# A change to a kernel

A Trainium2 kernel in Tile for eight cores. Each change is traced through the code before it is run; then its result is given, and at the end why.

## The inputs

From the reference program:

~~~python
D_MODEL = 2048
BATCH = 1
SEQ = 256
DEPTH = 1
N_META = 16
D_MIX = D_MODEL
D_SC = D_MIX // 2
D_CF = D_MIX - D_SC
SC_WIDTH = 3
CF_WIDTH = 31
D_IN = 3 * D_SC + 2 * D_CF
D_FF = 5632
FFN_RES_SCALE = 0.5
EPS = 1e-6
kernel_name = "hymba_parallel_shortconv_conformer_macaron"
_drawn_inputs = setup_float32
def setup_float32(seed: int = 0) -> dict:
    key = jax.random.key(0)
    ks = jax.random.split(key, 24)
    f32 = jnp.float32
    nrm = lambda k, shape, scale: (jax.random.normal(k, shape, f32) * scale).astype(f32)
    gain = lambda k, shape: 1.0 + 0.05 * jax.random.normal(k, shape, f32)
    L = DEPTH
    return {
        "x": jax.random.normal(ks[0], (BATCH, SEQ, D_MODEL), f32),
        "meta_tokens": nrm(ks[1], (N_META, D_MODEL), 1.0),
        "ffn1_norm": gain(ks[2], (L, D_MODEL)),
        "ffn1_w_gate": nrm(ks[3], (L, D_MODEL, D_FF), D_MODEL ** -0.5),
        "ffn1_w_up": nrm(ks[4], (L, D_MODEL, D_FF), D_MODEL ** -0.5),
        "ffn1_w_down": nrm(ks[5], (L, D_FF, D_MODEL), D_FF ** -0.5),
        "mix_norm": gain(ks[6], (L, D_MODEL)),
        "w_in": nrm(ks[7], (L, D_MODEL, D_IN), D_MODEL ** -0.5),
        "b_in": nrm(ks[8], (L, D_IN), 0.02),
        "conv_sc_w": nrm(ks[9], (L, SC_WIDTH, D_SC), SC_WIDTH ** -0.5),
        "conv_cf_w": nrm(ks[10], (L, CF_WIDTH, D_CF), CF_WIDTH ** -0.5),
        "conv_cf_b": nrm(ks[11], (L, D_CF), 0.02),
        "ln_cf_g": gain(ks[12], (L, D_CF)),
        "ln_cf_b": nrm(ks[13], (L, D_CF), 0.02),
        "w_out": nrm(ks[14], (L, D_MIX, D_MODEL), D_MIX ** -0.5),
        "ffn2_norm": gain(ks[15], (L, D_MODEL)),
        "ffn2_w_gate": nrm(ks[16], (L, D_MODEL, D_FF), D_MODEL ** -0.5),
        "ffn2_w_up": nrm(ks[17], (L, D_MODEL, D_FF), D_MODEL ** -0.5),
        "ffn2_w_down": nrm(ks[18], (L, D_FF, D_MODEL), D_FF ** -0.5),
        "final_norm": gain(ks[19], (D_MODEL,)),
    }
def setup_float32(seed=0):
    import zlib
    import numpy as np
    out = dict(_drawn_inputs(seed))
    spreads = {}
    factors = {'b_in': 2.828, 'conv_cf_b': 4.561, 'ln_cf_g': 2.959, 'ln_cf_b': 8.0, 'ffn2_norm': 3.503}
    for name, (base, spread) in spreads.items():
        noise = np.random.default_rng([zlib.crc32(name.encode()), seed]).standard_normal(out[name].shape)
        drawn = base * np.exp(spread * noise) if base else spread * noise
        out[name] = __import__('jax').numpy.asarray(drawn.astype(out[name].dtype))
    for name, factor in factors.items():
        out[name] = (out[name] * factor).astype(out[name].dtype)
    return out
def setup_inputs():
    return {k: jnp.asarray(v).astype(jnp.bfloat16) for k, v in setup_float32(0).items()}
~~~

## The kernel

This version passes the check below.

~~~python
from concourse import mybir
import concourse.bass as bass
import concourse.masks as masks
C = ("core_a", "core_b", "hbm")
G = [list(range(8))]
EPS = 1e-6
def input_shard_spec():
    col = (None, None, C)
    return {
        "x": col, "meta_tokens": (None, C), "ffn1_norm": (None, C),
        "ffn1_w_gate": col, "ffn1_w_up": col, "ffn1_w_down": col,
        "ffn2_w_gate": col, "ffn2_w_up": col, "ffn2_w_down": col,
        "w_out": col, "conv_sc_w": col, "conv_cf_w": col,
        "conv_cf_b": (None, C), "ln_cf_g": (None, C), "ln_cf_b": (None, C),
        "mix_norm": (None, C), "ffn2_norm": (None, C), "final_norm": (C,),
    }
def kernel(tc, ins, outs):
    nc = tc.nc
    bf = mybir.dt.bfloat16
    f32 = mybir.dt.float32
    AF = mybir.ActivationFunctionType
    OP = mybir.AluOpType
    ET = mybir.EngineType
    out = outs[0][:].flatten_outer_dims()
    T, TO, NM = 272, 256, 16
    V, A, P, PE, SP = nc.vector, nc.scalar, nc.gpsimd, nc.tensor, nc.sync
    ins = {k: v[:] for k, v in ins.items()}
    x = ins["x"][0]
    meta = ins["meta_tokens"]
    pid_s = nc.sync.partition_id()
    with (
        tc.sbuf_pool(name="sb", bufs=1) as sb,
        tc.sbuf_pool(name="tmp", bufs=2) as tmp,
        tc.psum_pool(name="pacc", bufs=5) as pacc,
        tc.psum_pool(name="ptp", bufs=1) as ptp,
        tc.psum_pool(name="pfin", bufs=2) as pfin,
    ):
        def st(shape, dt, name, tag=None):
            return sb.tile(shape, dt, name=name, tag=tag or name)
        def acc():
            return pacc.tile([128, 512], f32, name="acc")
        def tp(shape=(128, 512), dt=f32):
            return ptp.tile(list(shape), dt, name="tp")
        hA1 = [st([128, 8, T], bf, f"hA1_{j}") for j in range(6)]
        hA2 = [t[:, :, 0:TO] for t in hA1]
        xg1 = [st([128, 8, T], bf, f"xg1_{i}") for i in range(2)]
        xg2 = [t[:, :, 0:TO] for t in xg1]
        fin = [st([128, 8, 130], f32, f"fin_{i}") for i in range(2)]
        yA = [t[:, :, 0:TO // 2].bitcast(bf) for t in fin]
        stA = [st([128, 8, 4], f32, f"st_{i}") for i in range(4)]
        shared = [t[:] for t in hA1 + xg1 + fin + stA]
        with (
            tc.collective(replica_groups=G, shared_outs=shared, sems=27) as cc,
            tc.manual_schedule(engines={ET.PE, ET.SP, ET.DVE, ET.Activation, ET.Pool}),
        ):
            sems = list(cc.sems)
            def gather(dst, src, pattern="R p f -> S p R f"):
                s = sems.pop(0)
                inc = cc.remote_dma_broadcast_einops(dst, src, remote_sem=s, repeat=pattern)
                cc.wait_inc(s, inc, acquire=[dst])
            hist = []
            def dep(d, on):
                tc.add_manual_dep(
                    d.ins, on.ins.name,
                    mybir.DependencyInfo(mybir.DependencyClass.Sync, mybir.DependencyReason.DATA),
                    reason="pace")
            def wl(o, i, us=1.0, after=None):
                d = nc.sync.dma_start(out=o, in_=i)
                if after is not None:
                    dep(d, after)
                ahead = 0.0
                for prev, c in reversed(hist):
                    if ahead >= 2.4:
                        dep(d, prev)
                        break
                    ahead += c
                hist.append((d, us))
            xn = st([128, 2, 256], bf, "xn")
            xm = st([16, 256], bf, "xm")
            vA = st([2, 128], bf, "vA")
            vB = st([45, 128], bf, "vB")
            row = lambda n: ins[n].rearrange("o (k p) -> (o k) p", p=128)
            nc.sync.dma_start(out=xn[:], in_=x.rearrange("(t p) d -> p t d", p=128))
            nc.scalar.dma_start(out=vA[:], in_=row("ffn1_norm"))
            nc.scalar.dma_start(out=xm[:], in_=meta)
            def gu_load(pref, tagA):
                g = ins[pref + "_w_gate"][0].rearrange("(k p) f -> p k f", p=128)
                u = ins[pref + "_w_up"][0].rearrange("(k p) f -> p k f", p=128)
                gA = st([128, 16, 320], bf, pref + "gA", tagA + "g")
                uA = st([128, 16, 320], bf, pref + "uA", tagA + "u")
                gB = st([128, 16, 384], bf, pref + "gB", "gB") if pref == "ffn1" else None
                uB = st([128, 16, 384], bf, pref + "uB", "uB") if pref == "ffn1" else None
                return g, u, gA, uA, gB, uB
            W1 = gu_load("ffn1", "A1")
            def ldA(W, a, b, after=None):
                g, u, gA, uA, _, _ = W
                wl(gA[:, a:b], g[:, a:b, 0:320], 0.98, after)
                wl(uA[:, a:b], u[:, a:b, 0:320], 0.98, after)
            def ldB(W, a, b, after=None):
                g, u, _, _, gB, uB = W
                wl(gB[:, a:b], g[:, a:b, 320:704], 1.2, after)
                wl(uB[:, a:b], u[:, a:b, 320:704], 1.2, after)
            wl(W1[2][:, 0:2], W1[0][:, 0:2, 0:320], 0.5)
            wl(W1[2][:, 2:4], W1[0][:, 2:4, 0:320], 0.5)
            wl(W1[3][:, 0:4], W1[1][:, 0:4, 0:320], 0.98)
            mh = st([128, 4], f32, "mh")
            V.memset(mh[:], -0.5)
            jk = tmp.tile([128, 256], bf, name="jk")
            A.activation(jk[:, 0:4], mh[:], AF.Silu)
            A.dma_start(out=vB[0:2, :], in_=row("mix_norm"))
            A.dma_start(out=vB[2:4, :], in_=row("ffn2_norm"))
            A.dma_start(out=vB[9:40, :], in_=ins["conv_cf_w"][0])
            A.dma_start(out=vB[40:43, :], in_=ins["conv_sc_w"][0])
            A.dma_start(out=vB[43:44, :], in_=ins["ln_cf_g"])
            A.dma_start(out=vB[44:45, :], in_=ins["ln_cf_b"])
            bv = ins["b_in"].rearrange("o (g c) -> (o g) c", g=5)
            nc.sync.dma_start(out=vB[4:9, :], in_=bv[:, bass.ds(pid_s * 128, 128)])
            def down_load(pref):
                wd = ins[pref + "_w_down"][0].rearrange("(R f) c -> R f c", R=8)
                d = [st([128, 4, 256], bf, f"{pref}d0", "d0")]
                d += [st([128, 8, 256], bf, f"{pref}d{j + 1}", f"d{j + 1}") for j in range(5)]
                hv = wd[:, 0:64].rearrange("(k e) f c -> e f k c", e=2)
                wl(d[0][0:64], hv[0], 0.4)
                wl(d[0][64:128], hv[1], 0.4)
                for j in range(5):
                    v = wd[:, 64 + 128 * j:192 + 128 * j].rearrange("R p c -> p R c")
                    wl(d[j + 1][:, 0:4], v[:, 0:4], 0.8)
                    wl(d[j + 1][:, 4:8], v[:, 4:8], 0.8)
                return d
            idb = st([128, 128], bf, "idb")
            masks.make_identity(nc, idb[:])
            idf = st([128, 128], f32, "idf")
            masks.make_identity(nc, idf[:])
            onesf = st([128, 128], f32, "onesf")
            V.memset(onesf[:], 1.0)
            onesc = st([128, 1], bf, "onesc")
            V.memset(onesc[:], 1.0)
            onesb = st([1, 128], bf, "onesb")
            V.memset(onesb[:], 1.0)
            own = [st([128, 3], f32, f"own_{i}") for i in range(3)]
            for o in own:
                V.memset(o[:], 0.0)
            zp = st([128, 32 + T], bf, "zp")
            V.memset(zp[:, 0:32], 0.0)
            def powr(o):
                P.tensor_tensor(o, o, mh[:, 0:o.shape[1]], op=OP.pow)
            wz = st([128, T], bf, "wz")
            V.memset(wz[:], 0.0)
            wu = acc()
            def busy(n):
                for _ in range(n):
                    PE.matmul(wu[:, 0:T], wz[:, 0:128], wz[:], start=True, stop=True)
            busy(8)
            t = tp((128, 2), bf)
            PE.transpose(t[:], vA[:], idb[0:2, 0:2])
            g1c = st([128, 2], f32, "g1c")
            V.tensor_copy(g1c[:], t[:])
            xres = st([128, 2, T], f32, "xres")
            tt = []
            for i in range(2):
                t = pfin.tile([128, T], bf, name="pf")
                for h in range(2):
                    PE.transpose(t[:, 16 + 128 * h:144 + 128 * h], xn[:, h, i * 128:(i + 1) * 128], idb[:])
                PE.transpose(t[:, 0:16], xm[:, i * 128:(i + 1) * 128], idb[0:16, 0:16])
                xs = tmp.tile([128, T], bf, name="xs")
                last = V.tensor_scalar(xs[:], t[:], g1c[:, i:i + 1], None, op0=OP.mult)
                gather(xg1[i][:], xs[:])
                tt.append(t)
            busy(18)
            for h in range(2):
                A.activation(jk[:], xn[:, h, :], AF.Square, scale=2048 ** -0.5, accum_out=own[0][:, h:h + 1])
            A.activation(jk[0:16], xm[:], AF.Square, scale=2048 ** -0.5, accum_out=own[0][0:16, 2:3])
            V.tensor_scalar(own[0][:], own[0][:], EPS / 8, None, op0=OP.add)
            gather(stA[0][:, :, 0:3], own[0][:])
            wm1 = st([128, 16, 128], bf, "wmix1")
            wm2 = st([128, 16, 128], bf, "wmix2")
            def mixcopy(W, wm, a, b):
                V.tensor_copy(wm[:, a:b, 0:64], W[2][:, a:b, 0:64])
                V.tensor_copy(wm[:, a:b, 64:128], W[3][:, a:b, 0:64])
            vc = st([128, 45], f32, "vc")
            xresg = st([128, 2, T], f32, "xresg")
            hg = st([128, 2], f32, "hg")
            hb = st([128, 1], f32, "hb")
            id2 = st([128, 128], f32, "id2")
            dgc = st([128, 34, 128], bf, "dgc")
            def small_vectors():
                for i in range(2):
                    V.tensor_copy(xres[:, i, :], tt[i][:])
                t = tp((128, 45), bf)
                PE.transpose(t[:], vB[:], idb[0:45, 0:45])
                V.tensor_copy(vc[:], t[:])
                for i in range(2):
                    V.tensor_scalar(xresg[:, i, :], xres[:, i, :], vc[:, i:i + 1], None, op0=OP.mult)
                V.tensor_scalar(hg[:], vc[:, 0:2], 0.5, None, op0=OP.mult)
                V.tensor_scalar(hb[:], vc[:, 8:9], 0.5, None, op0=OP.mult)
                V.tensor_scalar(id2[:], idf[:], 2.0, None, op0=OP.mult)
                for k in range(16, 34):
                    A.activation(dgc[:, k, :], idb[:], AF.Copy, scale=vc[:, 9 + k:10 + k])
            wl(W1[2][:, 4:8], W1[0][:, 4:8, 0:320], 0.98)
            wl(W1[3][:, 4:8], W1[1][:, 4:8, 0:320], 0.98, last)
            for q in range(2, 4):
                ldA(W1, 4 * q, 4 * q + 4)
            for q in range(4):
                ldB(W1, 4 * q, 4 * q + 4)
            D1 = down_load("ffn1")
            Wi = st([128, 5, 2, 8, 128], bf, "Wi")
            wiv = ins["w_in"][0].rearrange("(r i p) (g c) -> p g i r c", i=2, p=128, g=5)
            def ldWi(order, after=None):
                for g, i in order:
                    wl(Wi[:, g, i], wiv[:, g, i, :, bass.ds(pid_s * 128, 128)], 1.46, after)
            ldWi(((3, 0), (4, 0), (3, 1)))
            bcf = st([1, 128], bf, "bcf")
            nc.sync.dma_start(out=bcf[:], in_=ins["conv_cf_b"])
            Wo = st([128, 16, 256], bf, "Wo")
            wov = ins["w_out"][0].rearrange("(k p) c -> p k c", p=128)
            W2 = gu_load("ffn2", "A2")
            CH = ((128, 0), (128, 128), (16, 256))
            CH2 = CH[:2]
            def stat_mm(t, src, chunks, m):
                for c in (0, 2, 1) if len(chunks) == 3 else (0, 1):
                    n, c0 = chunks[c]
                    PE.matmul(t[0:n, c:c + 1], src[:, m, c0:c0 + n], onesc[:], start=m == 0 and c == 0,
                              stop=m == 1 and c == 1)
            def stat_send(t, chunks, o, dst):
                si = V.tensor_scalar(o[:, 0:2], t[:, 0:2], EPS / 8, None, op0=OP.add)
                if len(chunks) > 2:
                    si = V.tensor_scalar(o[0:16, 2:3], t[0:16, 2:3], EPS / 8, None, op0=OP.add)
                nch = len(chunks)
                gather(dst[:, :, 0:nch], o[:, 0:nch])
                return si
            def stat_sum(src, chunks, name):
                nch = len(chunks)
                rr = tmp.tile([128, 4], f32, name="rr")
                V.reduce_sum(rr[:, 0:nch], src[:, :, 0:nch].rearrange("p r c -> p c r"), axis=mybir.AxisListType.X)
                powr(rr[:, 0:nch])
                t = tp()
                n_all = sum(n for n, _ in chunks)
                for c, (n, c0) in enumerate(chunks):
                    dg = st([128, 128], f32, f"{name}dg{c}", f"dg{c}")
                    V.tensor_scalar(dg[0:n, 0:n], idf[0:n, 0:n], rr[0:n, c:c + 1], None, op0=OP.mult)
                    PE.matmul(t[:, c0:c0 + n], onesf[0:n, :], dg[0:n, 0:n], start=True, stop=True)
                rb = st([128, n_all], f32, name, "rb")
                V.tensor_copy(rb[:], t[:, 0:n_all])
                return rb
            def silu(o, v):
                A.activation(o, v, AF.Silu)
            def half_out(a, rb, n, hA):
                tg = tmp.tile([128, T], f32, name="tg")
                V.tensor_tensor(tg[0:64, 0:n], a[0:64, 0:n], rb[0:64, 0:n], op=OP.mult)
                tu = tmp.tile([128, T], bf, name="tu")
                V.tensor_tensor(tu[0:64, 0:n], a[64:128, 0:n], rb[64:128, 0:n], op=OP.mult)
                sg = tmp.tile([128, T], bf, name="sg")
                silu(sg[0:64, 0:n], tg[0:64, 0:n])
                hh = tmp.tile([128, T], bf, name="hh")
                V.tensor_tensor(hh[0:64, 0:n], sg[0:64, 0:n], tu[0:64, 0:n], op=OP.mult)
                gather(hA[0][0:64], hh[0:64, 0:n])
            def half_move(hA):
                V.tensor_copy(hA[0][64:128, 0:8:2, :], hA[0][0:64, 1:8:2, :])
            def pair_out(ag, au, rb, n, dst):
                tg = tmp.tile([128, T], f32, name="tg")
                V.tensor_tensor(tg[:, 0:n], ag[:, 0:n], rb[:, 0:n], op=OP.mult)
                tu = tmp.tile([128, T], bf, name="tu")
                V.tensor_tensor(tu[:, 0:n], au[:, 0:n], rb[:, 0:n], op=OP.mult)
                sg = tmp.tile([128, T], bf, name="sg")
                silu(sg[:, 0:n], tg[:, 0:n])
                hh = tmp.tile([128, T], bf, name="hh")
                V.tensor_tensor(hh[:, 0:n], sg[:, 0:n], tu[:, 0:n], op=OP.mult)
                gather(dst[:], hh[:, 0:n])
            def lhsA(W, wm, m, k):
                if m == 0:
                    return wm[:, k, :]
                j, s = divmod(m - 1, 2)
                return W[2 + s][:, k, 64 + 128 * j:192 + 128 * j]
            korder = list(range(0, 16, 2)) + list(range(1, 16, 2))
            def gate_up(W, wm, xg, n, hA, mid, rbf, first):
                accG = [acc() for _ in range(5)]
                def mmG(m, ks):
                    for k in ks:
                        PE.matmul(accG[m][:, 0:n], lhsA(W, wm, m, k), xg[k % 2][:, k // 2, :],
                                  start=k == 0, stop=k == 15)
                if first:
                    plan = ((0, 2), (1, 3), range(4, 8), range(8, 12), range(12, 16))
                    copies = {0: (0, 4), 2: (4, 8), 3: (8, 16)}
                else:
                    plan = ((0, 2), (4, 6), (1, 3), (5, 7), range(8, 12), range(12, 16))
                    copies = {0: (0, 4), 1: (4, 8), 4: (8, 16)}
                for q, ks in enumerate(plan):
                    if q in copies:
                        k0, k1 = copies[q]
                        for k in range(k0, k1, 4):
                            mixcopy(W, wm, k, k + 4)
                    for m in (1, 3, 2, 4, 0) if first and q < len(plan) - 1 else range(5):
                        mmG(m, ks)
                    mid(q)
                    if q == (3 if first else 4):
                        rb = rbf()
                half_out(accG[0], rb, n, hA)
                for j in range(2):
                    pair_out(accG[1 + 2 * j], accG[2 + 2 * j], rb, n, hA[1 + j])
                if first:
                    for k in range(16):
                        V.tensor_scalar(dgc[:, k, :], idb[:], vc[:, 9 + k:10 + k], None, op0=OP.mult)
                groups = ((0, 1), (2,))
                for js in groups:
                    ab = {j: (acc(), acc()) for j in js}
                    step = 4 if len(js) > 1 else 16
                    for k0 in range(0, 16, step):
                        for j in js:
                            for s in range(2):
                                for k in range(k0, k0 + step):
                                    PE.matmul(ab[j][s][:, 0:n], W[4 + s][:, k, 128 * j:128 * j + 128],
                                              xg[k % 2][:, k // 2, :], start=k == 0, stop=k == 15)
                    if js[0] == 2:
                        half_move(hA)
                    for j in js:
                        pair_out(*ab[j], rb, n, hA[3 + j])
            gate_up(W1, wm1, xg1, T, hA1, lambda q: small_vectors() if q == 1 else None,
                    lambda: stat_sum(stA[0], ((128, 16), (128, 144), (16, 0)), "rb1"), True)
            kt = ([(1, r) for r in range(8)] + [(0, q) for q in range(4)] + [(j, r) for j in range(2, 6) for r in range(8)])
            def hop(hA, j, r):
                return hA[0][:, 2 * r, :] if j == 0 else hA[j][:, r, :]
            accD = [acc(), acc()]
            def mmD(m, q):
                j, r = kt[q]
                PE.matmul(accD[m][:, 0:T], D1[j][:, r, 128 * m:128 * m + 128], hop(hA1, j, r),
                          start=q == 0, stop=q == 43)
            for q in range(12):
                mmD(0, q)
                mmD(1, q)
            x1 = st([128, 2, T], f32, "x1")
            x1g = st([128, 2, T], f32, "x1g")
            sq = st([128, 2, T], bf, "sq")
            tst = tp()
            for m in range(2):
                for q in range(12, 44):
                    mmD(m, q)
                    if m == 1 and q == 30:
                        stat_mm(tst, sq, CH, 0)
                xs = tmp.tile([128, T], bf, name="xs")
                xsi = V.scalar_tensor_tensor(xs[:], accD[m][:, 0:T], hg[:, m:m + 1], xresg[:, m, :],
                                       op0=OP.mult, op1=OP.add)
                gather(xg1[m][:], xs[:])
                if m == 0:
                    ldWi(((4, 1),), xsi)
                V.scalar_tensor_tensor(x1[:, m, :], accD[m][:, 0:T], 0.5, xres[:, m, :],
                                       op0=OP.mult, op1=OP.add)
                A.activation(sq[:, m, :], x1[:, m, :], AF.Square, scale=2048 ** -0.5)
                V.tensor_scalar(x1g[:, m, :], x1[:, m, :], vc[:, 2 + m:3 + m], None, op0=OP.mult)
            accW = dict((m, acc()) for m in (3, 4, 1, 2, 0))
            def mmW(m, i, rs=range(8)):
                c0 = (16, 14, 14, 0, 0)[m]
                for r in rs:
                    PE.matmul(accW[m][:, c0:T], Wi[:, m, i, r, :], xg1[i][:, r, c0:T],
                              start=i == 0 and r == 0, stop=i == 1 and r == 7)
            mmW(3, 0)
            stat_mm(tst, sq, CH, 1)
            si = stat_send(tst, CH, own[1], stA[1])
            ldWi(((1, 0), (2, 0), (1, 1), (2, 1), (0, 0), (0, 1)), si)
            wl(Wo[:, 0:4], wov[:, 0:4], 0.8)
            wl(Wo[:, 4:8], wov[:, 4:8], 0.8)
            wl(Wo[:, 8:12], wov[:, 8:12], 0.8)
            mmW(4, 0)
            mmW(4, 1)
            rr = tmp.tile([128, 4], f32, name="rr")
            V.reduce_sum(rr[:, 0:3], stA[1][:, :, 0:3].rearrange("p r c -> p c r"), axis=mybir.AxisListType.X)
            powr(rr[:, 0:3])
            trb = tp()
            rb2 = st([128, T], f32, "rb2", "rb")
            for c in (2, 0, 1):
                n, c0 = CH[c]
                dg = st([128, 128], f32, f"rb2dg{c}", f"dg{c}")
                V.tensor_scalar(dg[0:n, 0:n], idf[0:n, 0:n], rr[0:n, c:c + 1], None, op0=OP.mult)
                PE.matmul(trb[:, c0:c0 + n], onesf[0:n, :], dg[0:n, 0:n], start=True, stop=True)
            mmW(3, 1)
            gv = st([128, T], f32, "gv")
            av = st([128, T], f32, "av", "xresg")
            for z0, z1 in ((0, 144), (144, T)):
                V.tensor_copy(rb2[:, z0:z1], trb[:, z0:z1])
                V.tensor_tensor(gv[:, z0:z1], accW[4][:, z0:z1], rb2[:, z0:z1], op=OP.mult)
                A.activation(gv[:, z0:z1], gv[:, z0:z1], AF.Tanh, bias=hb[:], scale=0.5)
                V.tensor_tensor(av[:, z0:z1], accW[3][:, z0:z1], rb2[:, z0:z1], op=OP.mult)
                V.tensor_scalar(gv[:, z0:z1], gv[:, z0:z1], 0.5, 0.5, op0=OP.mult, op1=OP.add)
                V.scalar_tensor_tensor(zp[:, 32 + z0:32 + z1], av[:, z0:z1], vc[:, 7:8], gv[:, z0:z1],
                                       op0=OP.add, op1=OP.mult)
            mmW(1, 0)
            lnp = st([128, 4], f32, "lnp")
            pzs = [acc(), acc()]
            for c in range(2):
                pz = pzs[c]
                for k in range(31):
                    PE.matmul(pz[:, 0:128], zp[:, 18 + k + 128 * c:146 + k + 128 * c], dgc[:, k, :],
                              start=k == 0, stop=False)
                PE.matmul(pz[:, 0:128], onesb[:], bcf[:], start=False, stop=True)
                A.activation(jk[:, 0:128], pz[:, 0:128], AF.Square, scale=1.0 / 32, accum_out=lnp[:, 2 + c:3 + c])
                lni = A.activation(jk[:, 128:256], pz[:, 0:128], AF.Copy, scale=1.0 / 1024, accum_out=lnp[:, c:c + 1])
            gather(stA[2][:], lnp[:])
            wl(Wo[:, 12:16], wov[:, 12:16], 0.8, lni)
            ldA(W2, 0, 4, lni)
            mmW(1, 1)
            mmW(2, 0)
            mmW(2, 1)
            ls = st([128, 4], f32, "ls")
            V.reduce_sum(ls[:], stA[2][:].rearrange("p r c -> p c r"), axis=mybir.AxisListType.X)
            vr = st([128, 2], f32, "vr")
            V.tensor_tensor(vr[:], ls[:, 0:2], ls[:, 0:2], op=OP.mult)
            V.tensor_tensor(vr[:], ls[:, 2:4], vr[:], op=OP.subtract)
            V.tensor_scalar(vr[:], vr[:], 0.0, EPS, op0=OP.max, op1=OP.add)
            powr(vr[:])
            cv = st([128, T], f32, "cv")
            V.tensor_tensor(cv[:, 14:T], accW[1][:, 14:T], rb2[:, 14:T], op=OP.mult)
            zn = st([128, 2, 128], bf, "zn")
            t = tp((128, TO), bf)
            yc = st([128, TO], bf, "yc")
            nb = st([128, 1], f32, "nb")
            V.tensor_scalar(nb[:], ls[:, 1:2], vr[:, 1:2], -1.0, op0=OP.mult, op1=OP.mult)
            V.tensor_scalar(zn[:, 0, :], pzs[0][:, 0:128], ls[:, 0:1], vr[:, 0:1], op0=OP.subtract, op1=OP.mult)
            A.activation(zn[:, 1, :], pzs[1][:, 0:128], AF.Identity, scale=vr[:, 1:2], bias=nb[:])
            mmW(0, 0)
            for c in range(2):
                PE.transpose(t[:, 128 * c:128 * c + 128], zn[:, c, :], idb[:])
            yci = A.activation(yc[:], t[:], AF.Silu, scale=vc[:, 43:44], bias=vc[:, 44:45])
            gather(yA[1], yc[:])
            vv = st([128, T], f32, "vv")
            V.tensor_tensor(vv[:, 14:T], accW[2][:, 14:T], rb2[:, 14:T], op=OP.mult)
            V.tensor_scalar(vv[:, 14:T], vv[:, 14:T], vc[:, 6:7], None, op0=OP.add)
            cvv = st([128, T], bf, "cvv")
            V.scalar_tensor_tensor(cvv[:, 14:T], cv[:, 14:T], vc[:, 5:6], vv[:, 14:T], op0=OP.add, op1=OP.mult)
            mmW(0, 1)
            ps = acc()
            for k in range(3):
                PE.matmul(ps[:, 0:TO], dgc[:, 31 + k, :], cvv[:, 14 + k:14 + k + TO], start=k == 0, stop=k == 2)
            bvv = st([128, TO], f32, "bvv", "cv")
            V.tensor_tensor(bvv[:], accW[0][:, 16:T], rb2[:, 16:T], op=OP.mult)
            ys = st([128, TO], bf, "ys")
            ysi = V.scalar_tensor_tensor(ys[:], bvv[:], vc[:, 4:5], ps[:, 0:TO], op0=OP.add, op1=OP.mult)
            gather(yA[0], ys[:])
            ldA(W2, 4, 8, ysi)
            wl(W2[2][:, 8:12], W2[0][:, 8:12, 0:320], 0.98)
            wl(W2[3][:, 8:12], W2[1][:, 8:12, 0:320], 0.98)
            accO = [acc(), acc()]
            def mmO(m, i):
                for r in range(8):
                    PE.matmul(accO[m][:, 0:TO], Wo[:, 8 * i + r, 128 * m:128 * m + 128], yA[i][:, r, :],
                              start=i == 1 and r == 0, stop=i == 0 and r == 7)
            mmO(0, 1)
            mmO(1, 1)
            x2 = st([128, 2, TO], f32, "x2", "xres")
            sq2 = st([128, 2, TO], bf, "sq2", "sq")
            tst = tp()
            for m in range(2):
                mmO(m, 0)
                xs = tmp.tile([128, T], bf, name="xs")
                xsi = V.scalar_tensor_tensor(xs[:, 0:TO], accO[m][:, 0:TO], vc[:, 2 + m:3 + m], x1g[:, m, 16:T],
                                       op0=OP.mult, op1=OP.add)
                gather(xg2[m][:], xs[:, 0:TO])
                V.tensor_tensor(x2[:, m, :], accO[m][:, 0:TO], x1[:, m, 16:T], op=OP.add)
                A.activation(sq2[:, m, :], x2[:, m, :], AF.Square, scale=2048 ** -0.5)
            gB2 = st([128, 16, 384], bf, "ffn2gB", "gB")
            uB2 = st([128, 16, 384], bf, "ffn2uB", "uB")
            W2 = W2[:4] + (gB2, uB2)
            ldA(W2, 12, 16, xsi)
            for q in range(4):
                ldB(W2, 4 * q, 4 * q + 4)
            pf = [pfin.tile([128, 512], f32, name="pf") for _ in range(2)]
            def residual(i):
                for h in range(2 - i):
                    PE.matmul(pf[h][:, 128 * i:128 * i + 128], x2[:, i, 128 * h:128 * h + 128], id2[:],
                              start=i == 0, stop=False)
            residual(0)
            def mid2(q):
                if q:
                    return
                stat_mm(tst, sq2, CH2, 0)
                stat_mm(tst, sq2, CH2, 1)
                stat_send(tst, CH2, own[2], stA[3])
                residual(1)
            gate_up(W2, wm2, xg2, TO, hA2, mid2,
                    lambda: stat_sum(stA[3], CH2, "rb3"), False)
            gfb = st([128, 256], bf, "gfb")
            nc.sync.dma_start(out=gfb[:], in_=ins["final_norm"].unsqueeze(0).to_broadcast([128, 256]))
            D2 = down_load("ffn2")
            def down(h, c0, c1, a):
                for q, (j, r) in enumerate(kt):
                    PE.matmul(a, hop(hA2, j, r)[:, 128 * h:128 * h + 128], D2[j][:, r, c0:c1],
                              start=False, stop=q == 43)
            fo = [st([128, 130], f32, f"fo{h}") for h in range(2)]
            jk2 = st([128, 256], bf, "jk2")
            fs = st([128, 3], f32, "fs")
            def down_out(h, c0, c1, a, col, n):
                V.scalar_tensor_tensor(fo[h][:, c0 // 2:c1 // 2].bitcast(bf), a, 0.5, gfb[:, c0:c1],
                                       op0=OP.mult, op1=OP.mult)
                A.activation(jk2[:, c0:c1], a, AF.Square, scale=0.5 * 2048 ** -0.5, accum_out=fs[:, n:n + 1])
                V.tensor_scalar(fo[h][:, col:col + 1], fs[:, n:n + 1], EPS / (8 if h == 0 else 16), None, op0=OP.add)
            down(0, 0, 256, pf[0][:, 0:256])
            down_out(0, 0, 256, pf[0][:, 0:256], 128, 0)
            gather(fin[0][:, :, 0:129], fo[0][:, 0:129])
            down(1, 0, 128, pf[1][:, 0:128])
            down_out(1, 0, 128, pf[1][:, 0:128], 128, 1)
            gather(fin[1][:, :, 0:64], fo[1][:, 0:64])
            pl = acc()[:, 0:128]
            PE.matmul(pl, x2[:, 1, 128:256], id2[:], start=True, stop=False)
            down(1, 128, 256, pl)
            down_out(1, 128, 256, pl, 129, 2)
            gather(fin[1][:, :, 64:130], fo[1][:, 64:130])
            oo = st([128, 2, 2048], bf, "oo", "Wo")
            for h in range(2):
                rs = tmp.tile([128, 1], f32, name="rs")
                V.reduce_sum(rs[:], fin[h][:, :, 128:129 + h], axis=mybir.AxisListType.XY)
                powr(rs[:])
                ov = oo[:, h, :].rearrange("p (r c) -> p r c", r=8)
                src = [fin[h][:, r0:r1, 0:128].bitcast(bf) for r0, r1 in ((0, 3), (3, 6), (6, 8))]
                V.tensor_scalar(ov[:, 0:3], src[0], rs[:], None, op0=OP.mult)
                A.activation(ov[:, 6:8], src[2], AF.Copy, scale=rs[:])
                V.tensor_scalar(ov[:, 3:6], src[1], rs[:], None, op0=OP.mult)
                for e, c0, c1 in ((nc.sync, 0, 768), (nc.scalar, 1536, 2048), (nc.sync, 768, 1536)):
                    e.dma_start(out=out[128 * h:128 * h + 128, c0:c1], in_=oo[:, h, c0:c1])
~~~

## The check

Each version is built for the chip and then run in the instruction-level simulator with its race detector on. The run must end, and the outputs must be finite and agree with the reference within bounds. A version can fail by a data race, a semaphore race, a deadlock, NaN or inf, wrong values, a read of memory that it has not written, or a refusal by the build. The simulator fills memory that was never written with NaN and refuses most reads of bytes that still belong to an earlier tile. Tile gives a tile its slot at its first write; tiles of one tag take their slots in the order in which the code first writes them, while other ready work may be reordered; a deadlock over slots is found when the kernel is built.

## Change 1, to the kernel above

~~~diff
--- before.py
+++ after.py
@@ -289,11 +289,12 @@
                         k0, k1 = copies[q]
                         for k in range(k0, k1, 4):
                             mixcopy(W, wm, k, k + 4)
-                    for m in (1, 3, 2, 4, 0) if first and q < len(plan) - 1 else range(5):
+                    last = q == len(plan) - 1
+                    for m in (1, 3, 2, 4, 0) if first and not last else range(5):
                         mmG(m, ks)
+                        if last and m == 1:
+                            rb = rbf()
                     mid(q)
-                    if q == (3 if first else 4):
-                        rb = rbf()
                 half_out(accG[0], rb, n, hA)
                 for j in range(2):
                     pair_out(accG[1 + 2 * j], accG[2 + 2 * j], rb, n, hA[1 + j])
@@ -370,12 +371,14 @@
                 n, c0 = CH[c]
                 dg = st([128, 128], f32, f"rb2dg{c}", f"dg{c}")
                 V.tensor_scalar(dg[0:n, 0:n], idf[0:n, 0:n], rr[0:n, c:c + 1], None, op0=OP.mult)
-                PE.matmul(trb[:, c0:c0 + n], onesf[0:n, :], dg[0:n, 0:n], start=True, stop=True)
-            mmW(3, 1)
+                if c == 1:
+                    mmW(3, 1)
+                to = accW[0] if c == 1 else trb
+                PE.matmul(to[:, c0:c0 + n], onesf[0:n, :], dg[0:n, 0:n], start=True, stop=True)
             gv = st([128, T], f32, "gv")
             av = st([128, T], f32, "av", "xresg")
             for z0, z1 in ((0, 144), (144, T)):
-                V.tensor_copy(rb2[:, z0:z1], trb[:, z0:z1])
+                V.tensor_copy(rb2[:, z0:z1], (accW[0] if z0 else trb)[:, z0:z1])
                 V.tensor_tensor(gv[:, z0:z1], accW[4][:, z0:z1], rb2[:, z0:z1], op=OP.mult)
                 A.activation(gv[:, z0:z1], gv[:, z0:z1], AF.Tanh, bias=hb[:], scale=0.5)
                 V.tensor_tensor(av[:, z0:z1], accW[3][:, z0:z1], rb2[:, z0:z1], op=OP.mult)
@@ -436,7 +439,6 @@
             gather(yA[0], ys[:])
             ldA(W2, 4, 8, ysi)
             wl(W2[2][:, 8:12], W2[0][:, 8:12, 0:320], 0.98)
-            wl(W2[3][:, 8:12], W2[1][:, 8:12, 0:320], 0.98)
             accO = [acc(), acc()]
             def mmO(m, i):
                 for r in range(8):
@@ -458,7 +460,8 @@
             gB2 = st([128, 16, 384], bf, "ffn2gB", "gB")
             uB2 = st([128, 16, 384], bf, "ffn2uB", "uB")
             W2 = W2[:4] + (gB2, uB2)
-            ldA(W2, 12, 16, xsi)
+            wl(W2[3][:, 8:12], W2[1][:, 8:12, 0:320], 0.98, xsi)
+            ldA(W2, 12, 16)
             for q in range(4):
                 ldB(W2, 4 * q, 4 * q + 4)
             pf = [pfin.tile([128, 512], f32, name="pf") for _ in range(2)]
~~~

### Trace

1. The hunks, in order:
- `gate_up`: adds a local `last`. `rb = rbf()` moves from after `mid(q)` (q==3 in the first call, q==4 in the second) into the last trip, after `mmG(1, ks)`. It touches tags `tp`, `rr`, `dg{c}`, `rb`.
- rb2 loop: `mmW(3, 1)` moves into the c==1 trip, and the c==1 matmul writes `accW[0]` in place of `trb`.
- z loop: the `rb2` copy reads `trb` for z0=0 and `accW[0]` for z0=144.
- Weight loads: the `W2[3][:, 8:12]` load moves below the ffn2 gB/uB tiles and takes the `xsi` dependency, while `ldA(W2, 12, 16)` loses it.

2. Hunk 1, is `rb` always bound? In the first call the plan has 5 entries, so `last` is true at q=4. There `first and not last` is false and the loop is `range(5)`, which meets m==1 once. In the second call the plan has 6 entries, so `last` is true at q=5, and `range(5)` again meets m==1. `half_out(accG[0], rb, n, hA)` follows, so `rb` is bound exactly once per call.

3. Does the local `last` hide the outer `last = V.tensor_scalar(...)`? The outer one is used in `wl(W1[3][:, 4:8], ..., last)` at kernel level. An assignment inside `gate_up` makes a separate local, and nothing in `gate_up` needs the outer value. This closes.

4. Can the moved `rbf` wait on something placed behind it? `stat_sum` reads `stA[0]` in the first call; its gather is written before `gate_up`. In the second call `stA[3]` is sent by `mid2(0)`, five trips earlier. The `tp` slot (bufs=1) last held the `small_vectors` tile in the first call, read by `V.tensor_copy(vc[:], t[:])` at q==1. In the second call it held `tst`, read by `stat_send` at q==0. Both readers come earlier, so the slot is free.

On PE the order is now accG[0], accG[1], the diagonal matmuls, then accG[2..4]. The diagonal matmuls need DVE reductions and the Pool `powr`, which need nothing from accG. On DVE the last `mixcopy` (trip 3 or 4) precedes `rbf`. No cycle arises here.

5. Hunk 2, which columns does each matmul write? `CH = ((128, 0), (128, 128), (16, 256))` and the loop is `for c in (2, 0, 1)`:
- c=2: n=16, c0=256. `to` is `trb`, so it writes `trb[:, 256:272]`.
- c=0: n=128, c0=0. `to` is `trb`, so it writes `trb[:, 0:128]`.
- c=1: n=128, c0=128. `mmW(3, 1)` runs, then `to` is `accW[0]`, so it writes `accW[0][:, 128:256]`.

Together the three cover 0:272, but split over two tiles at columns 128 and 256.

6. Hunk 2, which columns does the z loop read? It runs over `((0, 144), (144, T))` with T=272.
- z0=0: `trb[:, 0:144]`. The matmuls wrote `trb` at 0:128 and 256:272. Columns 128:144 of this tile have no writer.
- z0=144: `(accW[0] if z0 else trb)` is `accW[0]`, read at 144:272. Its only write so far is 128:256, so columns 256:272 have no writer yet.

Is there another write of `accW[0]` before that read? `mmW(0, 0)` and `mmW(0, 1)` write columns 0:272, but both stand after the z loop in the code (`mmW(0, 0)` follows the `zn` activation). Tile records the copy's dependencies on writes that precede it, and a later matmul becomes a writer behind that read. Nothing else writes `trb`: it is named only in this loop and in the copy. In the previous version all three matmuls went to `trb`, so 0:144 and 144:272 were both covered. The cut at 144 in the copy no longer agrees with the cut at 128 in the matmuls, and the 16-column c=2 piece lies in the wrong tile for its reader.

7. What lies in those bytes? The one `tp` slot held, in turn, the `small_vectors` tile, the rb1 tile of `stat_sum`, which wrote columns 0:272, and `tst`, which wrote columns 0:3. `trb` is a new tile on that slot. Its columns 128:144 therefore hold data of an earlier tile that `trb` never overwrote. For `accW[0]`, the five `acc` slots were used by `wu`, `accG`, the gate/up pairs and `accD`, all with columns up to 272, so its columns 256:272 hold older sums.

Does `start=True` zero the rest of the bank? The Trainium skill's PSUM page states that `first_mm` clears the has_written bits over the zero region and not the data, and that unwritten bytes keep their old contents. So neither range becomes valid data through the matmul. The first copy, `V.tensor_copy(rb2[:, 0:144], trb[:, 0:144])`, is unconditional and reads bytes of an earlier tile on every schedule.

8. Does the early write of `accW[0]` upset the slots? First writes now run accW[3], accW[4], accW[0], accW[1], pzs[0], pzs[1], accW[2], ps. The first three take slots beside the two of `accD`, whose readers come earlier. Then accW[1] and pzs[0] take the two `accD` slots. pzs[1] needs a sixth, which accW[3] or accW[4] frees in the z loop, and accW[2] takes the other. Those DVE reads need only the matmuls already issued, since `mmW(3, 1)` now precedes the c=1 matmul. `ps` needs one more; accW[1] frees it at `cv`, or pzs[0] and pzs[1] at `zn`, all before it. No slot deadlock.

9. Would accW[0] be spoiled for its real use? `mmW(0, 0)` starts with `start=i == 0 and r == 0`, so it restarts the sum over 0:272. It must wait for the DVE copy of 144:272, which Tile orders as a write after a read. That part holds. `trb` and `accW[0]` are in different pools, hence different banks, so the split itself creates no collision between the copy from `trb` and the write into `accW[0]`.

10. Hunk 4: are all `W2` pieces still loaded? `ldA(W2, 0, 4, lni)`, `ldA(W2, 4, 8, ysi)`, gate 8:12, then the moved up 8:12 and `ldA(W2, 12, 16)` cover both tiles. `W2 = W2[:4] + (gB2, uB2)` keeps `W2[3]` as the same `uA` tile. `xsi` is bound by the m=1 trip of the `mmO` loop, which precedes the line. It depends on `mmO` and `Wo`, whose loads are earlier in the code than the moved one, so nothing waits backwards. `ldA(W2, 12, 16)` writes tag-`A2` tiles, which have no earlier tenant. This hunk closes.

11. Ranking: hunks 1 and 4 hold. The read of `trb[:, 128:144]` is met first and is independent of timing; `accW[0][:, 256:272]` is a second fault of the same kind in the next trip. Wrong scales would follow if the read were allowed, but the simulator refuses most reads of bytes that still belong to an earlier tile. The forecast is a failure at the first `rb2` copy, as a read of unwritten bytes or another tile's bytes.

Verdict before the run: it reads memory that it has not written, or goes out of bounds (chance of passing: 3 in 100).

### Result

The version read memory that it had not written, or went out of bounds.

~~~text
concourse.bass_interp.WorkerFailure: Worker process crashed during simulation: 1 (exit code 1), 2 (exit code 1), 3 (exit code 1), 4 (exit code 1), 6 (exit code 1), 7 (exit code 1), 8 (exit code 1)
Worker 1 raised RuntimeError: Attempt to read data for psum tensor tp_759 (id: 26) accessed memory that's potentially conflicting with
- tp_396 (line 43, id: 11)
(The other workers' errors are in this exception's `raised`, and on stderr.)
~~~

## Trying a fix

Step 6 found it: tp_759 (id 26) is likely trb, read at unwritten 128:144; tp_396 (line 43, id 11) likely an earlier tenant. Setting CH to 16:144, 144:272, 0:16 mends this and accW[0][:, 256:272], matching the 144 cut; CH2 needs its old pieces.

~~~diff
--- before.py
+++ after.py
@@ -215,6 +215,6 @@
             wov = ins["w_out"][0].rearrange("(k p) c -> p k c", p=128)
             W2 = gu_load("ffn2", "A2")
-            CH = ((128, 0), (128, 128), (16, 256))
-            CH2 = CH[:2]
+            CH = ((128, 16), (128, 144), (16, 0))
+            CH2 = ((128, 0), (128, 128))
             def stat_mm(t, src, chunks, m):
                 for c in (0, 2, 1) if len(chunks) == 3 else (0, 1):
~~~

trb now gets 0:16 and 16:144, accW[0] gets 144:272, exactly what the two copies read. stat_mm uses the same CH, so each row's sum returns to its own column, and the widths 128, 128, 16 stay. CH2 is unchanged in value. No tile or byte is added. The remaining risk is a fault hidden behind the first, in the early slot of accW[0] or the moved rbf; both orders recount without a cycle. Chance of passing: 90 in 100.

The patched version passed the check.

The run confirms that the new `CH` cures the fault: writes and reads now part at column 144, in `trb` and in `accW[0]`. The patched version was not run on a chip. Nothing of the change is given up, and no order is added. The read cut could be moved instead, with the 16-column piece sent to `accW[0]`, but the first convolution block reads `zp` up to `z` column 144, so it would then wait for both passes. The `rbf` move and the load hunk passed only together with the rest.

## Why change 1 failed

The deciding rule is the check's own: most reads of bytes that still belong to an earlier tile are refused, that of a `V.tensor_copy` among them, and a tile owns no more of its slot than it has written. Before the change one tile received all three chunks, so its cut at 144 was harmless wherever the chunk borders lay.

A chip would be harmed too (not run): the Trainium skill's PSUM page says `first_mm` clears bits, not data, so stale scales would enter `rb2`.

The trace in hindsight. The forecast was right. Step 6 decided it, by setting the write cut at 128 against the read cut at 144. Its "`mmW(0, 0)` and `mmW(0, 1)` write columns 0:272" is false: `c0 = (16, 14, 14, 0, 0)[m]` gives 16:272. Step 9's "restarts the sum over 0:272" is false for the same reason. Neither touches the finding. Step 7's slot history omits the earlier `vA` transpose tile.

The second fault, `accW[0][:, 256:272]`, is absent from the patched version, whose c=1 matmul covers 144:272. The failing run stopped before it. The passing run supports the slot reasoning of step 8, since the patch leaves the first-write order unchanged.

To carry over. When one PSUM result is split over two tiles, check for each tile that its own writes, placed before the read, cover every column read from it; chunk borders that were free inside one tile become binding. Cutting writes and reads at the same column, as here, is one way to meet this.
